# A change to a kernel

A Trainium2 kernel in Tile. Each change is traced through the code before it is run; then its result is given, and at the end why.

## The inputs

From the reference program:

~~~python
D_MODEL = 2048
BATCH = 1
SEQ = 256
DEPTH = 1
DEC_BATCH = 8
DEC_SEQ = 1
PAST_LEN = 2048
PAGE_SIZE = 128
D_MIX = D_MODEL
D_A = D_MIX // 2
D_B = D_MIX - D_A
H_A = 4
DK = D_A // H_A
DV = D_A // H_A
G_B = 8
CONV_W = 3
D_FF = 5504
CHUNK = 64
GATE_CAP = 15.0
EPS = 1e-6
D_IN_TOT = 4 * D_A + 2 * H_A + 3 * D_B
kernel_name = "hymba_mlstm_shortconv_macaron_step"
_drawn_inputs = setup_inputs
def setup_inputs(seed: int = 0) -> dict:
    key = jax.random.key(seed)
    ks = iter(jax.random.split(key, 32))
    f32 = jnp.float32
    def nrm(shape, scale):
        return jax.random.normal(next(ks), shape, f32) * scale
    def gain(shape):
        return 1.0 + nrm(shape, 0.05)
    b_in = jax.random.normal(next(ks), (DEPTH, H_A), f32) * 0.1
    b_fg = 3.0 + jax.random.normal(next(ks), (DEPTH, H_A), f32) * 0.1
    return {
        "x_prompt": nrm((BATCH, SEQ, D_MODEL), 1.0),
        "x_sample": nrm((DEC_BATCH, DEC_SEQ, D_MODEL), 1.0),
        "state_mlstm_C": nrm((DEPTH, DEC_BATCH, H_A, DK, DV), 0.1),
        "state_mlstm_n": nrm((DEPTH, DEC_BATCH, H_A, DK), 0.1),
        "state_mlstm_m": nrm((DEPTH, DEC_BATCH, H_A), 1.0),
        "state_conv": nrm((DEPTH, DEC_BATCH, CONV_W - 1, D_B), 1.0),
        "norm_ffn1": gain((DEPTH, D_MODEL)),
        "ffn1_gate": nrm((DEPTH, D_MODEL, D_FF), D_MODEL ** -0.5),
        "ffn1_up": nrm((DEPTH, D_MODEL, D_FF), D_MODEL ** -0.5),
        "ffn1_down": nrm((DEPTH, D_FF, D_MODEL), D_FF ** -0.5),
        "norm_mix": gain((DEPTH, D_MODEL)),
        "w_in": nrm((DEPTH, D_MODEL, D_IN_TOT), D_MODEL ** -0.5),
        "b_gates": jnp.concatenate([b_in, b_fg], axis=-1),
        "conv_w": nrm((DEPTH, CONV_W, D_B), CONV_W ** -0.5),
        "conv_b": nrm((DEPTH, D_B), 0.02),
        "norm_mlstm": gain((DEPTH, D_A)),
        "norm_conv": gain((DEPTH, D_B)),
        "w_out": nrm((DEPTH, D_MIX, D_MODEL), D_MIX ** -0.5),
        "norm_ffn2": gain((DEPTH, D_MODEL)),
        "ffn2_gate": nrm((DEPTH, D_MODEL, D_FF), D_MODEL ** -0.5),
        "ffn2_up": nrm((DEPTH, D_MODEL, D_FF), D_MODEL ** -0.5),
        "ffn2_down": nrm((DEPTH, D_FF, D_MODEL), D_FF ** -0.5),
        "norm_final": gain((D_MODEL,)),
    }
def setup_inputs(seed=0):
    import zlib
    import numpy as np
    out = dict(_drawn_inputs(seed))
    spreads = {}
    factors = {'conv_b': 4.82, 'norm_mlstm': 3.775, 'norm_ffn2': 3.65}
    for name, (base, spread) in spreads.items():
        noise = np.random.default_rng([zlib.crc32(name.encode()), seed]).standard_normal(out[name].shape)
        drawn = base * np.exp(spread * noise) if base else spread * noise
        out[name] = __import__('jax').numpy.asarray(drawn.astype(out[name].dtype))
    for name, factor in factors.items():
        out[name] = (out[name] * factor).astype(out[name].dtype)
    return out
~~~

## The kernel

This version passes the check below. Parts that the changes do not touch are left out, as marked.

~~~python
from contextlib import ExitStack
import concourse.bass as bass
import concourse.tile as tile
from concourse import mybir
from concourse.masks import make_identity
from concourse._compat import with_exitstack
F32 = mybir.dt.float32
F32R = mybir.dt.float32r
AF = mybir.ActivationFunctionType
ALU = mybir.AluOpType
D = 2048
KB = D // 128
SEQ = 256
NS = 8
T = SEQ + NS
DFF = 5504
NFB = DFF // 128
HALVES = (range(0, 22), range(22, NFB))
DA = 1024
NH = 4
HD = 256
EPS = 1e-6
CAP = 15.0
RS = {n: (2.0 * n) ** (-1.0 / 3.0) for n in (D, HD, 128)}
WK = 8
AHEAD = 3
WARM = 8
FIRST = [(0, 1), (1, 1)] + [(k, 2) for k in range(2, KB, 2)]
V_N1, V_MIX, V_N2, V_FIN = 0, 16, 32, 48
V_ML, V_NC, V_CB, V_CW = 64, 72, 80, 88
NV = 112
Q, K, V, O, GB, GC, XC = (8 * i for i in range(7))
def head_blocks(hd):
    return [p + 2 * hd + i for p in (Q, K, V) for i in range(2)]
def conv_blocks(cb):
    return [GC + cb, XC + cb, GB + cb]
MIX_ORDER = "h0 c0 c1 h1 c2 c3 h2 c4 c5 h3 c6 c7 o0 o1 o2 o3 o4 o5 o6 o7".split()
def mix_blocks(item):
    n = int(item[1])
    return {"h": head_blocks, "c": conv_blocks, "o": lambda ob: [O + ob]}[item[0]](n)
def weight_plan(a):
    plan = []
    def add(key, src, n, m=128):
        parts = -(-n // WK)
        cut = [n * i // parts for i in range(parts + 1)]
        for k0, k1 in zip(cut, cut[1:]):
            plan.append((key, src[:, k0:k1, :], k1 - k0, m, False))
    def ffn(layer, first):
        gu, d = a[f"w{layer}gu"], a[f"w{layer}d"]
        for half, blocks in enumerate(HALVES):
            for j in blocks:
                if j >= first:
                    add((layer, "g", j), gu[j, 0], KB)
                    add((layer, "u", j), gu[j, 1], KB)
            for db in range(KB):
                b0, b1 = blocks[0], blocks[-1] + 1
                add((layer, "d", half, db), d[db][:, b0:b1, :], b1 - b0)
    four = a["w1gu"][0:2].rearrange("j g p k m -> p (j g) k m")
    for k0, n in FIRST:
        plan.append(("four", four[:, :, k0 : k0 + n, :], 4 * n, 128, True))
    ffn("1", 2)
    add("gates", a["wg"], KB, 64)
    for item in MIX_ORDER:
        for b in mix_blocks(item):
            add(("in", b), a["win"][b], KB)
    for db in range(KB):
        add(("out", db), a["wout"][db], KB)
    ffn("2", 0)
    return plan
@with_exitstack
def hymba_step(ctx: ExitStack, tc: tile.TileContext, a: dict):
    nc = tc.nc
    PSUM = bass.MemoryType.PSUM
    const = ctx.enter_context(tc.tile_pool(name="const", bufs=1))
    hpool = ctx.enter_context(tc.tile_pool(name="hpool", bufs=1))
    xpool = ctx.enter_context(tc.tile_pool(name="xpool", bufs=1))
    wpool = ctx.enter_context(tc.tile_pool(name="wpool", bufs=3))
    tmp = ctx.enter_context(tc.tile_pool(name="tmp", bufs=2))
    psum = ctx.enter_context(tc.tile_pool(name="psum", bufs=4, space=PSUM))
    vecs = const.tile([128, NV], F32, name="vecs")
    h = []
    hpair = []
    for kb in range(0, KB, 2):
        t = hpool.tile([128, 2, T], F32, name=f"h{kb}", tag=f"h{kb}")
        hpair.append(t)
        h += [t[:, 0, :], t[:, 1, :]]
    bg = const.tile([64, 1], F32, name="bg")
    nc.gpsimd.dma_start(bg, a["bg"])
    ctx.enter_context(tc.manual_schedule())
    nc.scalar.dma_start(h[0], a["xt"][:, 0, :])
    nc.scalar.dma_start(vecs, a["vecs"])
    ones = const.tile([128, 128], F32, name="ones")
    nc.vector.memset(ones, 1.0)
    warm = const.tile([128, 1], F32, name="warm")
    nc.vector.memset(warm, 0.0)
    nc.scalar.copy(warm, warm)
    for _ in range(WARM):
        idle = psum.tile([128, 512], F32, tag="ps", name="idle", bufs=8)
        nc.tensor.matmul(idle[:, :128], ones, ones, start=True, stop=True)
    zeros = const.tile([128, SEQ], F32, name="zeros")
    nc.vector.memset(zeros, 0.0)
    eps = {}
    for n, s in RS.items():
        eps[n] = const.tile([128, 1], F32, name=f"eps{n}")
        nc.vector.memset(eps[n], EPS / (s * s))
    ident = const.tile([128, 128], F32, name="ident")
    make_identity(nc, ident)
    plan = weight_plan(a)
    ready = []
    def fetch():
        if not plan:
            return
        key, src, n, m, four = plan.pop(0)
        raw = wpool.tile([128, WK, 128], F32, tag="wraw", name="wraw", bufs=4)[:, :n, :m]
        dst = raw.rearrange("p (f k) m -> p f k m", f=4) if four else raw
        nc.sync.dma_start(dst, src)
        hi = wpool.tile([128, WK, 128], F32R, tag="whi", name="whi", bufs=AHEAD + 1)
        nc.scalar.copy(hi[:, :n, :m], raw)
        lo = wpool.tile([128, WK, 128], F32R, tag="wlo", name="wlo", bufs=AHEAD + 1)
        nc.vector.tensor_tensor(
            lo[:, :n, :m], raw, hi[:, :n, :m].bitcast(F32), op=ALU.subtract
        )
        ready.append((key, hi, lo, n))
    seq, agenda = [0], {}
    def at(delta, fn, *args):
        agenda.setdefault(int(seq[0]) + delta, []).append((fn, args))
    def tick(step=None):
        if step is None:
            seq[0] = int(seq[0]) + 1
        else:
            seq[0] += step
        for fn, args in agenda.pop(seq[0], []):
            fn(*args)
    def bank():
        return psum.tile([128, 512], F32, tag="ps", name="ps", bufs=8)
    def three(ps, wh, wl, xk, first, last):
        nc.tensor.matmul(ps, wh, xk[:, 0, :], start=first, stop=False)
        nc.tensor.matmul(ps, wh, xk[:, 1, :], start=False, stop=False)
        nc.tensor.matmul(ps, wl, xk[:, 0, :], start=False, stop=last)
    def product(key, x, order, m=128):
        tick()
        ps = bank()[:m, :T]
        k, half = 0, 0.5
        while k < len(order):
            while plan and len(ready) < AHEAD:
                fetch()
            got, hi, lo, n = ready.pop(0)
            assert got == key, (got, key)
            for i in range(n):
                three(
                    ps, hi[:, i, :m], lo[:, i, :m], x[order[k]], k == 0, k == len(order) - 1
                )
                k += 1
            fetch()
            tick(half)
            half = 0
        return ps
    def products4(x, ahead):
        ps = [bank()[:, :T] for _ in range(4)]
        ahead(FIRST[0])
        fetch()
        for g, (k0, n) in enumerate(FIRST):
            if g + 1 < len(FIRST):
                ahead(FIRST[g + 1])
                fetch()
            else:
                while len(ready) < AHEAD + 1:
                    fetch()
            _, hi, lo, _ = ready.pop(0)
            for k in range(n):
                for j in range(4):
                    three(
                        ps[j], hi[:, n * j + k, :], lo[:, n * j + k, :], x[k0 + k],
                        k0 + k == 0, k0 + k == KB - 1,
                    )
        return ps
    def t264(tag, bufs=2, p=128):
        return tmp.tile([p, T], F32, tag=tag, name=tag, bufs=bufs)
    def split(dst, src, gain=None):
        if gain is None:
            nc.scalar.copy(dst[:, 0, :], src)
            nc.vector.tensor_tensor(
                dst[:, 1, :], src, dst[:, 0, :].bitcast(F32), op=ALU.subtract
            )
        else:
            nc.scalar.activation(dst[:, 0, :], src, AF.Copy, scale=gain)
            nc.vector.scalar_tensor_tensor(
                dst[:, 1, :], src, gain, dst[:, 0, :].bitcast(F32),
                op0=ALU.mult, op1=ALU.subtract,
            )
    def rsqrt(out, ssum, n, later=False):
        s = RS[n]
        y = t264("rs_y", 1)
        w = ssum.shape[-1]
        nc.scalar.activation(
            y[:, :w], ssum, AF.Abs_reciprocal_sqrt, bias=eps[n], scale=1.0 / (n * s * s)
        )
        def newton():
            q = t264("rs_q", 1)
            nc.vector.scalar_tensor_tensor(
                q[:, :w], y[:, :w], -1.0, y[:, :w], op0=ALU.mult, op1=ALU.mult
            )
            nc.vector.scalar_tensor_tensor(
                q[:, :w], ssum, n * EPS, q[:, :w], op0=ALU.add, op1=ALU.mult
            )
            nc.vector.scalar_tensor_tensor(
                out, q[:, :w], 3.0 * n * s * s, y[:, :w], op0=ALU.add, op1=ALU.mult
            )
        if later:
            return newton
        newton()
    def column_sums(*src):
        ps = bank()[:, : src[0].shape[-1]]
        for i, s in enumerate(src):
            nc.tensor.matmul(ps, ones, s, start=(i == 0), stop=(i == len(src) - 1))
        return ps
    class Norm:
        def __init__(self, tag, col):
            self.tag, self.col, self.x, self.acc = tag, col, [None] * KB, None
        def block(self, kb, by_act=False):
            self.cut(kb)
            self.square(kb, by_act)
        def cut(self, kb):
            x = xpool.tile([128, 2, T], F32R, tag=f"x{kb}", name=f"x{self.tag}{kb}")
            split(x, h[kb], vecs[:, self.col + kb : self.col + kb + 1])
            self.x[kb] = x
            return x
        def square(self, kb, by_act=False):
            new = self.acc is None
            sq = t264("acc", 1) if new else t264("sq")
            if by_act:
                nc.scalar.activation(sq, h[kb], AF.Square)
            else:
                nc.gpsimd.tensor_tensor(sq, h[kb], h[kb], op=ALU.mult)
            if new:
                self.acc = sq
            else:
                nc.gpsimd.tensor_tensor(self.acc, self.acc, sq, op=ALU.add)
        def finish(self, *rest):
            self.r = t264("rstd", 1)
            rsqrt(self.r, column_sums(self.acc, *rest), D)
    def ffn(layer, norm, done, start=None):
        with tc.tile_pool(name=f"act_{norm.tag}", bufs=1) as apool:
            first = True
            for half, blocks in enumerate(HALVES):
                act = {}
                for i, j in enumerate(blocks):
                    if start is not None and j < 2:
                        if j == 0:
                            ps4 = start()
                        pg, pu = ps4[2 * j : 2 * j + 2]
                    else:
                        pg = product((layer, "g", j), norm.x, range(KB))
                        pu = None
                    if first:
                        norm.finish()
                        first = False
                    zg = t264("ta")
                    nc.vector.tensor_tensor(zg, pg, norm.r, op=ALU.mult)
                    sg = t264("tb")
                    nc.scalar.activation(sg, zg, AF.Silu)
                    if pu is None:
                        pu = product((layer, "u", j), norm.x, range(KB))
                    zu = t264("tc")
                    nc.vector.tensor_tensor(zu, pu, norm.r, op=ALU.mult)
                    nc.vector.tensor_tensor(zu, zu, sg, op=ALU.mult)
                    t = apool.tile([128, 2, T], F32R, tag=f"a{i}", name=f"a{i}")
                    split(t, zu)
                    act[j] = t
                for db in range(KB):
                    ps = product((layer, "d", half, db), act, list(blocks))
                    nc.vector.scalar_tensor_tensor(
                        h[db], ps, 0.5, h[db], op0=ALU.mult, op1=ALU.add
                    )
                    if half == 1:
                        done(db)
    n1 = Norm("1", V_N1)
    def ahead(part):
        k0, n = part
        if k0:
            nc.sync.dma_start(
                hpair[k0 // 2][:, k0 % 2 : k0 % 2 + n, :], a["xt"][:, k0 : k0 + n, :]
            )
        for kb in range(k0, k0 + n):
            n1.block(kb, kb % 2 == 0)
    nm = Norm("m", V_MIX)
    ffn("1", n1, nm.block, lambda: products4(n1.x, ahead))
    n2 = Norm("2", V_N2)
    mix(tc, a, nm, n2, h, dict(
        const=const, tmp=tmp, psum=psum, ident=ident, ones=ones, zeros=zeros, vecs=vecs, bg=bg,
        product=product, split=split, rsqrt=rsqrt, column_sums=column_sums, t264=t264,
        bank=bank, at=at, tick=tick,
    ))
    nf = Norm("f", V_FIN)
    def done(kb):
        gain = vecs[:, V_FIN + kb : V_FIN + kb + 1]
        if kb < KB - 1:
            nf.square(kb)
            nc.scalar.activation(h[kb], h[kb], AF.Copy, scale=gain)
        else:
            sq = t264("sq")
            nc.vector.tensor_tensor(sq, h[kb], h[kb], op=ALU.mult)
            nf.finish(sq)
            nc.scalar.activation(h[kb], h[kb], AF.Copy, scale=gain)
    ffn("2", n2, done)
    for kb in range(KB):
        nc.vector.tensor_tensor(h[kb], h[kb], nf.r, op=ALU.mult)
        if kb < 2:
            nc.sync.dma_start(a["yt"][:, kb, :], h[kb])
        elif kb % 2:
            nc.sync.dma_start(a["yt"][:, kb - 1 : kb + 1, :], hpair[kb // 2])
def mix(tc, a, nm, n2, h, e):
    nc = tc.nc
    const, tmp, psum, vecs, zeros, ones = (
        e["const"], e["tmp"], e["psum"], e["vecs"], e["zeros"], e["ones"])
    ident, bg = e["ident"], e["bg"]
    product, split, rsqrt, column_sums, t264 = (
        e["product"], e["split"], e["rsqrt"], e["column_sums"], e["t264"])
    bank, at, tick = e["bank"], e["at"], e["tick"]
    all_k = range(KB)
    def project(b, out=None, tag="ta"):
        ps = product(("in", b), nm.x, all_k)
        z = out if out is not None else t264(tag)
        nc.vector.tensor_tensor(z, ps, nm.r, op=ALU.mult)
        return z
    outer = ExitStack()
    keep = outer.enter_context(tc.tile_pool(name="keep", bufs=1))
    x3 = [None] * 16
    for cb in range(8):
        x3[8 + cb] = keep.tile([128, 2, T], F32R, tag=f"yb{cb}", name=f"yb{cb}")
    ha = [keep.tile([128, 2, T], F32, tag=f"ha{i}", name=f"ha{i}") for i in range(NH)]
    inner = ExitStack()
    mp = inner.enter_context(tc.tile_pool(name="mixp", bufs=1))
    psg = product("gates", nm.x, all_k, m=64)
    nm.finish()
    zg = t264("ta", p=64)
    nc.vector.tensor_tensor(zg, psg, nm.r[:64], op=ALU.mult)
    bg15 = const.tile([64, 1], F32, name="bg15")
    nc.vector.tensor_scalar_mul(bg15, bg, 1.0 / CAP)
    gl = mp.tile([64, T], F32, name="gl")
    la, lb, lc = (t264(tag, p=64) for tag in ("tb", "tc", "yc"))
    f = slice(32, 64)
    rows = mp.tile([8, 2 * HD + 2], F32, tag="r", name="rows")
    rows = rows[:4, : 2 * SEQ].rearrange("p (j t) -> p j t", j=2)
    drows = tc.dram_tile([4, 2, SEQ], F32, name="drows")
    icol = mp.tile([128, 2, 4], F32, name="icol")
    sm = mp.tile([8, 6, 4], F32, name="sm")
    mi, ms, si, wi, em, rd = (sm[:, i, :] for i in range(6))
    m0 = mp.tile([8, 4], F32, name="m0")
    nc.gpsimd.dma_start(m0, a["m0"])
    buf = mp.tile([128, 8, NS, 2], F32, name="buf")
    nc.gpsimd.dma_start(buf, a["conv0"])
    cvp = mp.tile([128, 8, 2], F32, name="cvp")
    cvs = mp.tile([128, 8, NS, 2], F32, name="cvs")
    def gates_cap():
        nc.scalar.activation(zg, zg, AF.Tanh, bias=bg15, scale=1.0 / CAP)
        nc.vector.tensor_scalar_mul(gl, zg, CAP)
        nc.scalar.activation(la[f], gl[f], AF.Abs)
        nc.scalar.activation(la[f], la[f], AF.Exp, scale=-1.0)
    def gates_log():
        nc.vector.tensor_scalar_add(lb[f], la[f], 2.0)
        nc.vector.reciprocal(lb[f], lb[f])
        nc.vector.tensor_tensor(la[f], la[f], lb[f], op=ALU.mult)
        nc.vector.tensor_tensor(lb[f], la[f], la[f], op=ALU.mult)
        nc.vector.tensor_scalar_mul(lc[f], lb[f], 1.0 / 15.0)
    def gates_series():
        for n in (13, 11, 9, 7, 5, 3):
            nc.vector.scalar_tensor_tensor(
                lc[f], lc[f], 1.0 / n, lb[f], op0=ALU.add, op1=ALU.mult
            )
    def gates_rows():
        nc.vector.scalar_tensor_tensor(lc[f], lc[f], 1.0, la[f], op0=ALU.add, op1=ALU.mult)
        nc.vector.tensor_scalar_min(lb[f], gl[f], 0.0)
        nc.vector.scalar_tensor_tensor(gl[f], lc[f], -2.0, lb[f], op0=ALU.mult, op1=ALU.add)
        nc.vector.tensor_copy(rows[:, 0, :], gl[32:36, :SEQ])
        nc.vector.tensor_tensor_scan(
            rows[:, 1, :], rows[:, 0, :], gl[0:4, :SEQ], 0.0, op0=ALU.add, op1=ALU.max
        )
        nc.gpsimd.dma_start(drows, rows)
        nc.gpsimd.dma_start(a["m_p"], rows[:, 1, SEQ - 1 : SEQ])
    def gates_by_token():
        pst = bank()
# ... lines 383 to 390 left out
        gs = mp.tile([8, 64], F32, name="gs")
# ... lines 392 to 397 left out
        nc.scalar.activation(em, ms, AF.Exp, scale=-1.0)
# ... lines 399 to 401 left out
    class Head:
        def __init__(self, hd):
            self.hd = hd
            self.n = mp.tile([8, HD], F32, tag="n", name="n")
# ... lines 406 to 412 left out
            for n, b in enumerate(head_blocks(hd)):
                t = mp.tile([128, T], F32, tag=f"qkv{n}", name="qkv", bufs=2)
# ... lines 415 to 437 left out
        def load_decays(self):
            self.bc = mp.tile([128, 2, SEQ], F32, tag="bc", name="bc", bufs=1)
            nc.gpsimd.dma_start(self.bc, drows[self.hd].partition_broadcast(128))
        def mask_log_f(self):
            self.ex = []
            for sb in range(2):
                w = SEQ - 128 * sb
                x = mp.tile([128, w], F32, tag=f"ex{sb}", name="ex", bufs=2)
                nc.gpsimd.affine_select(
                    x, self.bc[:, 0, 128 * sb :], pattern=[[1, w]], compare_op=ALU.is_gt,
                    fill=0.0, base=0, channel_multiplier=-1,
                )
                self.ex.append(x)
        def decays(self):
            for sb, x in enumerate(self.ex):
                w = SEQ - 128 * sb
                nc.vector.tensor_tensor_scan(
                    x, x, zeros[:, :w], icol[:, sb, self.hd : self.hd + 1],
                    op0=ALU.add, op1=ALU.add,
                )
                nc.vector.tensor_tensor(x, x, self.bc[:, 1, 128 * sb :], op=ALU.subtract)
        def decays_exp(self):
            for x in self.ex:
                nc.scalar.activation(x, x, AF.Exp)
            self.emb = mp.tile([128, SEQ], F32, tag="emb", name="emb", bufs=2)
            nc.scalar.activation(self.emb, self.bc[:, 1, :], AF.Exp, scale=-1.0)
        def mask_decays(self):
            for sb, x in enumerate(self.ex):
                nc.gpsimd.affine_select(
                    x, x, pattern=[[1, SEQ - 128 * sb]], compare_op=ALU.is_ge,
                    fill=0.0, base=0, channel_multiplier=-1,
                )
        def scores(self):
            self.ps = ps = bank()
            for sb in range(2):
                w = SEQ - 128 * sb
                for i in range(2):
                    nc.tensor.matmul(
                        ps[:, 256 * sb : 256 * sb + w],
                        self.k[i][:, 128 * sb : 128 * sb + 128], self.q[i][:, 128 * sb : SEQ],
                        start=(i == 0), stop=(i == 1),
                    )
        def weigh(self):
            self.p = []
            for sb in range(2):
                w = SEQ - 128 * sb
                t = mp.tile([128, w], F32, tag=f"p{sb}", name="p")
                nc.vector.scalar_tensor_tensor(
                    t, self.ps[:, 256 * sb : 256 * sb + w], 1.0 / 16.0, self.ex[sb],
                    op0=ALU.mult, op1=ALU.mult,
                )
                self.p.append(t)
        def by_token(self):
            self.pk, self.pv = pk, pv = bank(), bank()
            for sb in range(2):
                for i in range(2):
                    c = slice(256 * sb + 128 * i, 256 * sb + 128 * i + 128)
                    s = slice(128 * sb, 128 * sb + 128)
                    nc.tensor.transpose(pk[:, c], self.k[i][:, s], ident)
                    nc.tensor.transpose(pv[:, c], self.v[i][:, s], ident)
        def keys_values(self):
            pk, pv = self.pk, self.pv
            self.vt = vt = mp.tile([128, 2, HD + 1], F32, tag="vt", name="vt")
            nc.gpsimd.memset(vt[:, :, HD : HD + 1], 1.0)
            self.kt = kt = mp.tile([128, 2, HD], F32, tag="kt", name="kt")
            for sb in range(2):
                w = SEQ - 128 * sb
                nc.vector.tensor_scalar(
                    kt[:, sb, :], pk[:, 256 * sb : 256 * sb + 256],
                    self.ex[sb][:, w - 1 : w], 1.0 / 16.0, op0=ALU.mult, op1=ALU.mult,
                )
            nc.scalar.copy(vt[:, :, :HD], pv.rearrange("p (s c) -> p s c", s=2))
# ... lines 510 to 522 left out
        def size(self):
            self.den = mp.tile([128, SEQ], F32, tag="den", name="den")
            nc.scalar.activation(self.den, self.pd[:, :SEQ], AF.Abs)
        def invert(self):
            nc.vector.tensor_tensor(self.den, self.den, self.emb, op=ALU.max)
            nc.vector.reciprocal(self.den, self.den)
        def divide(self):
            for eb in range(2):
                nc.vector.tensor_tensor(
                    ha[self.hd][:, eb, :SEQ], self.pn[:, 256 * eb : 256 * eb + 256], self.den,
                    op=ALU.mult,
                )
        def state(self):
            self.pc = []
            for db in range(2):
                pc = bank()
                self.pc.append(pc)
                for sb in range(2):
                    nc.tensor.matmul(
                        pc[:, : HD + 1], self.kt[:, sb, 128 * db : 128 * db + 128],
                        self.vt[:, sb, :], start=(sb == 0), stop=(sb == 1),
                    )
        def keep_state(self):
            co = mp.tile([128, 2, HD + 1], F32, tag="co", name="co")
            for db, pc in enumerate(self.pc):
                nc.scalar.copy(co[:, db, :], pc[:, : HD + 1])
            nc.gpsimd.dma_start(a["c_p"][:, self.hd], co)
        def samples(self):
            self.pq = pq = bank()
            for i in range(2):
                nc.tensor.transpose(
                    pq[:8, 128 * i : 128 * i + 128], self.q[i][:, SEQ:T], ident
                )
                nc.tensor.transpose(
                    pq[:8, 256 + 128 * i : 384 + 128 * i], self.k[i][:, SEQ:T], ident
                )
        def sample_vectors(self):
            hd, pq = self.hd, self.pq
            self.vs = vs = mp.tile([128, 2, NS], F32, tag="vs", name="vs", bufs=2)
            for i in range(2):
                nc.gpsimd.tensor_copy(vs[:, i, :], self.v[i][:, SEQ:T])
            r = mp.tile([8, 2 * HD + 2], F32, tag="r", name="r")
# ... lines 565 to 573 left out
            junk = mp.tile([128, HD], F32, tag="jk", name="jk")[:8]
# ... lines 575 to 586 left out
        def sample_state(self, n):
            c = mp.tile([128, 2, 2, HD], F32, tag="cs", name="cs", bufs=3)
            nc.gpsimd.dma_start(
                c, a["c0"][2 * n : 2 * n + 2, self.hd].rearrange("b p e d -> p b e d")
            )
            self.c.append(c)
        def sample_rows(self, n):
            rb = mp.tile([128, 2, 2 * HD + 2], F32, tag="rb", name="rb", bufs=3)
            nc.gpsimd.dma_start(rb, self.dr[2 * n : 2 * n + 2].partition_broadcast(128))
            self.rb.append(rb)
        def sample_update(self, n):
            rb, c = self.rb[n], self.c[n]
            for b in range(2):
                wk = rb[:, b, HD : 2 * HD]
                vk = mp.tile([128, HD], F32, tag="vk", name="vk", bufs=2)
# ... lines 602 to 608 left out
                for eb, add in enumerate((vk, wk)):
                    nc.gpsimd.tensor_tensor(c[:, b, eb], c[:, b, eb], add, op=ALU.add)
        def sample_output(self, n):
            rb, c = self.rb[n], self.c[n]
            nc.gpsimd.dma_start(
                a["c_s"][2 * n : 2 * n + 2, self.hd].rearrange("b p e d -> p b e d"), c
            )
            num = mp.tile([128, 2, 2], F32, tag="num", name="num", bufs=2)
            jk = mp.tile([128, HD], F32, tag="jk", name="jk", bufs=1)
# ... lines 618 to 623 left out
            for eb in range(2):
                nc.vector.tensor_tensor(
                    ha[self.hd][:, eb, SEQ + 2 * n : SEQ + 2 * n + 2], num[:, eb, :],
                    rb[:, :, 2 * HD + 1], op=ALU.mult,
                )
        def squares(self):
            x = ha[self.hd]
            self.sq, sq1 = t264("rs"), t264("rs_q", 1)
            for i, t in enumerate((self.sq, sq1)):
                nc.gpsimd.tensor_tensor(t, x[:, i, :], x[:, i, :], op=ALU.mult)
            nc.gpsimd.tensor_tensor(self.sq, self.sq, sq1, op=ALU.add)
        def norm(self):
            self.rs = t264("rs")
            self.newton = rsqrt(self.rs, column_sums(self.sq), HD, later=True)
        def scale(self):
            self.newton()
            x, rs = ha[self.hd], self.rs
            for i in range(2):
                nc.vector.tensor_tensor(x[:, i, :], x[:, i, :], rs, op=ALU.mult)
    class Conv:
        def __init__(self, cb):
            self.cb = cb
            self.zc = project(GC + cb, tag="ta")
            self.zx = project(XC + cb, tag="tb")
            at(1, self.inputs)
            at(1.5, self.first_tap)
            at(2, self.other_taps)
            at(3, self.gated)
            at(3.5, self.square)
            at(4, self.sums)
            at(4.5, self.scale)
            at(5, self.high)
            at(5.5, self.low)
            self.zb = project(GB + cb, tag="tc")
        def inputs(self):
            cb, zc, zx = self.cb, self.zc, self.zx
            self.u = u = mp.tile([128, SEQ + 2 + 3 * NS], F32, tag="u", name="u", bufs=2)
            us = u[:, SEQ + 2 :].rearrange("p (b j) -> p b j", j=3)
            nc.gpsimd.memset(u[:, 0:2], 0.0)
            nc.vector.tensor_tensor(u[:, 2 : SEQ + 2], zc[:, :SEQ], zx[:, :SEQ], op=ALU.mult)
            nc.gpsimd.tensor_copy(us[:, :, 0:2], buf[:, cb])
            nc.vector.tensor_tensor(us[:, :, 2], zc[:, SEQ:], zx[:, SEQ:], op=ALU.mult)
            nc.gpsimd.tensor_copy(cvp[:, cb, :], u[:, SEQ : SEQ + 2])
            nc.gpsimd.tensor_copy(cvs[:, cb], us[:, :, 1:3])
            self.y = y = t264("yc")
            self.taps = (
                (y[:, :SEQ], lambda j: u[:, j : j + SEQ]),
                (y[:, SEQ:], lambda j: us[:, :, j]),
            )
        def col(self, j):
            return vecs[:, V_CW + 8 * j + self.cb : V_CW + 8 * j + self.cb + 1]
        def first_tap(self):
            bias = vecs[:, V_CB + self.cb : V_CB + self.cb + 1]
            for dst, tap in self.taps:
                nc.scalar.activation(dst, tap(0), AF.Identity, bias=bias, scale=self.col(0))
        def other_taps(self):
            for dst, tap in self.taps:
                for j in (1, 2):
                    nc.vector.scalar_tensor_tensor(
                        dst, tap(j), self.col(j), dst, op0=ALU.mult, op1=ALU.add
                    )
        def gated(self):
            y = self.y
            nc.vector.tensor_tensor(y, y, self.zb, op=ALU.mult)
        def square(self):
            self.sq = t264("sq")
            nc.scalar.activation(self.sq, self.y, AF.Square)
        def sums(self):
            self.rs = t264("rs")
            self.newton = rsqrt(self.rs, column_sums(self.sq), 128, later=True)
        def scale(self):
            self.newton()
            col = vecs[:, V_NC + self.cb : V_NC + self.cb + 1]
            nc.vector.scalar_tensor_tensor(
                self.y, self.y, col, self.rs, op0=ALU.mult, op1=ALU.mult
            )
        def high(self):
            nc.scalar.copy(x3[8 + self.cb][:, 0, :], self.y)
        def low(self):
            t = x3[8 + self.cb]
            nc.vector.tensor_tensor(
                t[:, 1, :], self.y, t[:, 0, :].bitcast(F32), op=ALU.subtract
            )
    def gate(ob):
        zo = project(O + ob, tag="ta")
        so = t264("tb")
        nc.scalar.activation(so, zo, AF.Sigmoid)
        t = ha[ob // 2][:, ob % 2, :]
        nc.vector.scalar_tensor_tensor(
            t, t, vecs[:, V_ML + ob : V_ML + ob + 1], so, op0=ALU.mult, op1=ALU.mult
        )
    last = len(MIX_ORDER) - 2
    for item in MIX_ORDER[:last]:
        {"h": Head, "c": Conv, "o": gate}[item[0]](int(item[1]))
    nc.gpsimd.dma_start(a["conv_p"], cvp)
    nc.gpsimd.dma_start(a["conv_s"], cvs)
    inner.close()
    with tc.tile_pool(name="x3a", bufs=1, reuse_waits="tile") as x3p:
        def cut(ob):
            x3[ob] = x3p.tile([128, 2, T], F32R, tag=f"xa{ob}", name=f"xa{ob}")
            split(x3[ob], ha[ob // 2][:, ob % 2, :])
        tail = [int(item[1]) for item in MIX_ORDER[last:]]
        for ob in range(8):
            if ob not in tail:
                at(1 + 0.5 * (ob // 2), cut, ob)
        for ob in tail:
            gate(ob)
            cut(ob)
        order = list(range(8, 16)) + list(range(8))
        for db in range(KB):
            ps = product(("out", db), x3, order)
            nc.vector.tensor_tensor(h[db], h[db], ps, op=ALU.add)
            n2.block(db)
    outer.close()
def _f(x):
    import numpy as np
    return np.ascontiguousarray(x)
def _blocks(w, cols=128):
    k, n = w.shape
    return _f(w.reshape(k // 128, 128, n // cols, cols).transpose(2, 1, 0, 3))
def _cols(v):
    return v.reshape(-1, 128).T
def kernel(**inputs):
    import numpy as np
    import concourse.bacc as bacc
    from concourse.bass_utils import run_bass_kernel_spmd
    i = {k: np.asarray(v) for k, v in inputs.items()}
    arrays = {}
    x = np.concatenate([i["x_prompt"].reshape(SEQ, D), i["x_sample"].reshape(NS, D)], 0)
    arrays["xt"] = _f(x.T.reshape(KB, 128, T).transpose(1, 0, 2))
    for n in "12":
        g, u = _blocks(i[f"ffn{n}_gate"][0]), _blocks(i[f"ffn{n}_up"][0])
# ... lines 756 to 762 left out
    arrays["win"] = _blocks(np.concatenate([w[:, :g0], w[:, c0:]], 1))
    order = list(range(8, 16)) + list(range(8))
    wo = i["w_out"][0].reshape(KB, 128, D)[order].reshape(D, D)
    arrays["wout"] = _blocks(wo)
    bg = np.zeros((64, 1), w.dtype)
    bg[0:4, 0], bg[32:36, 0] = i["b_gates"][0, :4], i["b_gates"][0, 4:]
    arrays["bg"] = bg
    arrays["vecs"] = _f(np.concatenate(
        [_cols(i["norm_ffn1"][0]), _cols(i["norm_mix"][0]), _cols(i["norm_ffn2"][0]),
         _cols(i["norm_final"]), _cols(i["norm_mlstm"][0]), _cols(i["norm_conv"][0]),
# ... lines 773 to 778 left out
    outs = {
        "yt": (128, KB, T), "c_p": (128, NH, 2, HD + 1), "m_p": (NH, 1), "conv_p": (128, 8, 2),
        "c_s": (NS, NH, 128, 2, HD), "n_s": (NS, NH, HD), "m_s": (NS, NH),
        "conv_s": (128, 8, NS, 2),
# ... lines 783 to 785 left out
    for name, arr in arrays.items():
        feed[f"in_{name}"] = arr
        aps[name] = nc.dram_tensor(f"in_{name}", arr.shape, F32, kind="ExternalInput").ap()
    for name, shape in outs.items():
        aps[name] = nc.dram_tensor(f"out_{name}", shape, F32, kind="ExternalOutput").ap()
# ... lines 791 to 810 left out
~~~

## The check

Each version is built for the chip and then run in the instruction-level simulator with its race detector on. The run must end, and the outputs must be finite and agree with the reference within bounds. A version can fail by a data race, a semaphore race, a deadlock, NaN or inf, wrong values, a read of memory that it has not written, or a refusal by the build. The simulator fills memory that was never written with NaN and refuses most reads of bytes that still belong to an earlier tile. Tile gives a tile its slot at its first write; tiles of one tag take their slots in the order in which the code first writes them, while other ready work may be reordered; a deadlock over slots is found when the kernel is built. The race detector takes semaphore waits and drains, with what follows from them, as order. Queue order serves between TensorE's matmuls and transposes, except in the row-tile case below; on another engine it does not order a compute instruction's write after an earlier compute instruction's read, whatever the distance. It also counts as data races, when nothing orders them, two engines on one PSUM bank and 32-partition quadrant, reads included; two matmuls from different row tiles of one tiling mode into one bank and quadrant; and two Pool instructions in which different Q7 cores both read or both write the same 16 partitions, the cores being counted from each operand's start partition. A wait on an engine's compute instruction covers its earlier compute instructions. Most reads of SBUF or PSUM bytes last written under another tensor's name are refused, padding included.

## Change 1, to the kernel above

~~~diff
--- before.py
+++ after.py
@@ -6,6 +6,7 @@
 from concourse._compat import with_exitstack
 F32 = mybir.dt.float32
 F32R = mybir.dt.float32r
+F16 = mybir.dt.float16
 AF = mybir.ActivationFunctionType
 ALU = mybir.AluOpType
 D = 2048
@@ -21,10 +22,14 @@
 HD = 256
 EPS = 1e-6
 CAP = 15.0
-RS = {n: (2.0 * n) ** (-1.0 / 3.0) for n in (D, HD, 128)}
 WK = 8
-AHEAD = 3
 WARM = 8
+SW, SX, S3 = 2.0**14, 2.0**8, 2.0**8
+SA = {"1": 2.0**9, "2": 2.0**7}
+SEEN = 16
+SUMS = (2.0**20, 2.0**60)
+SQUARES = (2.0, 2.0**29)
+NSTAT = 320
 FIRST = [(0, 1), (1, 1)] + [(k, 2) for k in range(2, KB, 2)]
 V_N1, V_MIX, V_N2, V_FIN = 0, 16, 32, 48
 V_ML, V_NC, V_CB, V_CW = 64, 72, 80, 88
@@ -67,10 +72,22 @@
         add(("out", db), a["wout"][db], KB)
     ffn("2", 0)
     return plan
+def hymba_step(tc: tile.TileContext, a: dict):
+    with tc.tile_pool(name="verdict", bufs=1) as pool:
+        bad = pool.tile([1, 1], mybir.dt.int32, name="bad")
+        step(tc, a, bad)
+        again = tc.nc.values_load(bad, min_val=0, max_val=1)
+    with tc.If(again > 0):
+        step(tc, a)
 @with_exitstack
-def hymba_step(ctx: ExitStack, tc: tile.TileContext, a: dict):
+def step(ctx: ExitStack, tc: tile.TileContext, a: dict, bad=None):
     nc = tc.nc
     PSUM = bass.MemoryType.PSUM
+    half_size = bad is not None
+    PART = F16 if half_size else F32R
+    sw, sx, s3 = (SW, SX, S3) if half_size else (1.0, 1.0, 1.0)
+    sa = SA if half_size else {"1": 1.0, "2": 1.0}
+    AHEAD = 5 if half_size else 3
     const = ctx.enter_context(tc.tile_pool(name="const", bufs=1))
     hpool = ctx.enter_context(tc.tile_pool(name="hpool", bufs=1))
     xpool = ctx.enter_context(tc.tile_pool(name="xpool", bufs=1))
@@ -99,27 +116,43 @@
         nc.tensor.matmul(idle[:, :128], ones, ones, start=True, stop=True)
     zeros = const.tile([128, SEQ], F32, name="zeros")
     nc.vector.memset(zeros, 0.0)
-    eps = {}
-    for n, s in RS.items():
-        eps[n] = const.tile([128, 1], F32, name=f"eps{n}")
-        nc.vector.memset(eps[n], EPS / (s * s))
+    rs, eps = {}, {}
+    for n, g in ((D, 1.0 / (sw * sx)), (D, 1.0), (HD, 1.0), (128, 1.0)):
+        rs[n, g] = s = (g / (2.0 * n)) ** (1.0 / 3.0)
+        eps[n, g] = const.tile([128, 1], F32, name=f"eps{n}_{g}")
+        nc.vector.memset(eps[n, g], EPS / (s * s))
+    gains = vecs
+    if half_size:
+        gains = const.tile([128, V_FIN], F32, name="gains")
+        nc.vector.tensor_scalar_mul(gains, vecs[:, :V_FIN], sx)
     ident = const.tile([128, 128], F32, name="ident")
     make_identity(nc, ident)
     plan = weight_plan(a)
     ready = []
+    def high(dst, src, scale=1.0):
+        if half_size or not isinstance(scale, float):
+            nc.scalar.activation(dst, src, AF.Copy, scale=scale)
+        else:
+            nc.scalar.copy(dst, src)
+    def low(dst, src, hi, scale=1.0):
+        hi = hi if half_size else hi.bitcast(F32)
+        if half_size or not isinstance(scale, float):
+            nc.vector.scalar_tensor_tensor(
+                dst, src, scale, hi, op0=ALU.mult, op1=ALU.subtract
+            )
+        else:
+            nc.vector.tensor_tensor(dst, src, hi, op=ALU.subtract)
     def fetch():
         if not plan:
             return
         key, src, n, m, four = plan.pop(0)
-        raw = wpool.tile([128, WK, 128], F32, tag="wraw", name="wraw", bufs=4)[:, :n, :m]
+        raw = wpool.tile([128, WK, 128], F32, tag="wraw", name="wraw", bufs=AHEAD + 1)[:, :n, :m]
         dst = raw.rearrange("p (f k) m -> p f k m", f=4) if four else raw
         nc.sync.dma_start(dst, src)
-        hi = wpool.tile([128, WK, 128], F32R, tag="whi", name="whi", bufs=AHEAD + 1)
-        nc.scalar.copy(hi[:, :n, :m], raw)
-        lo = wpool.tile([128, WK, 128], F32R, tag="wlo", name="wlo", bufs=AHEAD + 1)
-        nc.vector.tensor_tensor(
-            lo[:, :n, :m], raw, hi[:, :n, :m].bitcast(F32), op=ALU.subtract
-        )
+        hi = wpool.tile([128, WK, 128], PART, tag="whi", name="whi", bufs=AHEAD + 1)
+        high(hi[:, :n, :m], raw, sw)
+        lo = wpool.tile([128, WK, 128], PART, tag="wlo", name="wlo", bufs=AHEAD + 1)
+        low(lo[:, :n, :m], raw, hi[:, :n, :m], sw)
         ready.append((key, hi, lo, n))
     seq, agenda = [0], {}
     def at(delta, fn, *args):
@@ -176,24 +209,66 @@
         return ps
     def t264(tag, bufs=2, p=128):
         return tmp.tile([p, T], F32, tag=tag, name=tag, bufs=bufs)
-    def split(dst, src, gain=None):
-        if gain is None:
-            nc.scalar.copy(dst[:, 0, :], src)
-            nc.vector.tensor_tensor(
-                dst[:, 1, :], src, dst[:, 0, :].bitcast(F32), op=ALU.subtract
-            )
-        else:
-            nc.scalar.activation(dst[:, 0, :], src, AF.Copy, scale=gain)
-            nc.vector.scalar_tensor_tensor(
-                dst[:, 1, :], src, gain, dst[:, 0, :].bitcast(F32),
-                op0=ALU.mult, op1=ALU.subtract,
-            )
-    def rsqrt(out, ssum, n, later=False):
-        s = RS[n]
+    def split(dst, src, scale):
+        high(dst[:, 0, :], src, scale)
+        low(dst[:, 1, :], src, dst[:, 0, :], scale)
+    stat = squares = None
+    stats, norms, verdicts = [], [], []
+    if half_size:
+        stat = const.tile([128, NSTAT], F32, name="stat")
+        nc.gpsimd.memset(stat, 2.0 * SUMS[0])
+        squares = const.tile([128, 8], F32, name="squares")
+    def watch(ps, rows=None):
+        if half_size:
+            j = len(stats)
+            stats.append(j)
+            for r in rows or [slice(0, 128)]:
+                nc.vector.tensor_reduce(
+                    stat[r, j : j + 1], ps[r, T - SEEN : T], axis=mybir.AxisListType.X,
+                    op=ALU.add, apply_absolute_value=True,
+                )
+    def watch_norm(ssum):
+        if half_size:
+            j = 2 * len(norms)
+            norms.append(j)
+            for i, op in enumerate((ALU.min, ALU.add)):
+                nc.vector.tensor_reduce(
+                    squares[:, j + i : j + i + 1], ssum, axis=mybir.AxisListType.X, op=op
+                )
+    def judge(x, bounds, turn=None):
+        n = x.shape[-1]
+        ok = tmp.tile([128, NSTAT], F32, tag="ok", name="ok", bufs=1)[:, :n]
+        nc.vector.tensor_scalar(ok, x, bounds[0], None, op0=ALU.is_ge)
+        nc.vector.scalar_tensor_tensor(
+            ok, x, bounds[1], ok, op0=ALU.is_le, op1=ALU.mult
+        )
+        if turn is not None:
+            nc.vector.tensor_scalar(
+                ok[:, turn], ok[:, turn], -1.0, 1.0, op0=ALU.mult, op1=ALU.add
+            )
+        all_ok = const.tile([128, 1], F32, name=f"verdict{len(verdicts)}")
+        nc.vector.tensor_reduce(all_ok, ok, axis=mybir.AxisListType.X, op=ALU.min)
+        verdicts.append(all_ok)
+    def try_overflow():
+        w = const.tile([128, 2, 128], F16, name="w_over")
+        x = const.tile([128, 2, SEEN], F16, name="x_over")
+        one = ones[:, :SEEN]
+        for which in range(2):
+            for t, src, scale in ((w, ones, 1e9 if which == 0 else 1.0),
+                                  (x, one, 1e9 if which == 1 else 1.0)):
+                split(t, src, scale)
+            ps = bank()[:, T - SEEN : T]
+            three(ps, w[:, 0, :], w[:, 1, :], x, True, True)
+            nc.vector.tensor_reduce(
+                stat[:, which : which + 1], ps, axis=mybir.AxisListType.X, op=ALU.add,
+                apply_absolute_value=True,
+            )
+    def rsqrt(out, ssum, n, g=1.0, later=False):
+        s = rs[n, g]
         y = t264("rs_y", 1)
         w = ssum.shape[-1]
         nc.scalar.activation(
-            y[:, :w], ssum, AF.Abs_reciprocal_sqrt, bias=eps[n], scale=1.0 / (n * s * s)
+            y[:, :w], ssum, AF.Abs_reciprocal_sqrt, bias=eps[n, g], scale=1.0 / (n * s * s)
         )
         def newton():
             q = t264("rs_q", 1)
@@ -221,8 +296,8 @@
             self.cut(kb)
             self.square(kb, by_act)
         def cut(self, kb):
-            x = xpool.tile([128, 2, T], F32R, tag=f"x{kb}", name=f"x{self.tag}{kb}")
-            split(x, h[kb], vecs[:, self.col + kb : self.col + kb + 1])
+            x = xpool.tile([128, 2, T], PART, tag=f"x{kb}", name=f"x{self.tag}{kb}")
+            split(x, h[kb], gains[:, self.col + kb : self.col + kb + 1])
             self.x[kb] = x
             return x
         def square(self, kb, by_act=False):
@@ -236,9 +311,12 @@
                 self.acc = sq
             else:
                 nc.gpsimd.tensor_tensor(self.acc, self.acc, sq, op=ALU.add)
-        def finish(self, *rest):
+        def finish(self, *rest, last=False):
             self.r = t264("rstd", 1)
-            rsqrt(self.r, column_sums(self.acc, *rest), D)
+            self.ssum = column_sums(self.acc, *rest)
+            rsqrt(self.r, self.ssum, D, 1.0 if last else 1.0 / (sw * sx))
+            if not last:
+                at(2, watch_norm, self.ssum)
     def ffn(layer, norm, done, start=None):
         with tc.tile_pool(name=f"act_{norm.tag}", bufs=1) as apool:
             first = True
@@ -257,6 +335,7 @@
                         first = False
                     zg = t264("ta")
                     nc.vector.tensor_tensor(zg, pg, norm.r, op=ALU.mult)
+                    watch(pg)
                     sg = t264("tb")
                     nc.scalar.activation(sg, zg, AF.Silu)
                     if pu is None:
@@ -264,17 +343,22 @@
                     zu = t264("tc")
                     nc.vector.tensor_tensor(zu, pu, norm.r, op=ALU.mult)
                     nc.vector.tensor_tensor(zu, zu, sg, op=ALU.mult)
-                    t = apool.tile([128, 2, T], F32R, tag=f"a{i}", name=f"a{i}")
-                    split(t, zu)
+                    t = apool.tile([128, 2, T], PART, tag=f"a{i}", name=f"a{i}")
+                    split(t, zu, sa[layer])
+                    watch(pu)
                     act[j] = t
                 for db in range(KB):
                     ps = product((layer, "d", half, db), act, list(blocks))
                     nc.vector.scalar_tensor_tensor(
-                        h[db], ps, 0.5, h[db], op0=ALU.mult, op1=ALU.add
+                        h[db], ps, 0.5 / (sw * sa[layer]), h[db], op0=ALU.mult, op1=ALU.add
                     )
                     if half == 1:
                         done(db)
+                    watch(ps)
     n1 = Norm("1", V_N1)
+    if half_size:
+        stats += [0, 1]
+        at(8, try_overflow)
     def ahead(part):
         k0, n = part
         if k0:
@@ -289,7 +373,8 @@
     mix(tc, a, nm, n2, h, dict(
         const=const, tmp=tmp, psum=psum, ident=ident, ones=ones, zeros=zeros, vecs=vecs, bg=bg,
         product=product, split=split, rsqrt=rsqrt, column_sums=column_sums, t264=t264,
-        bank=bank, at=at, tick=tick,
+        bank=bank, at=at, tick=tick, watch=watch, high=high, low=low, PART=PART, s3=s3,
+        out_scale=1.0 / (sw * s3),
     ))
     nf = Norm("f", V_FIN)
     def done(kb):
@@ -300,8 +385,14 @@
         else:
             sq = t264("sq")
             nc.vector.tensor_tensor(sq, h[kb], h[kb], op=ALU.mult)
-            nf.finish(sq)
+            nf.finish(sq, last=True)
             nc.scalar.activation(h[kb], h[kb], AF.Copy, scale=gain)
+    early = []
+    def judge_early():
+        early.append(len(stats))
+        judge(stat[:, : early[0]], SUMS, slice(0, 2))
+    if half_size:
+        at(2 * NFB + 2 * KB - 8, judge_early)
     ffn("2", n2, done)
     for kb in range(KB):
         nc.vector.tensor_tensor(h[kb], h[kb], nf.r, op=ALU.mult)
@@ -309,6 +400,18 @@
             nc.sync.dma_start(a["yt"][:, kb, :], h[kb])
         elif kb % 2:
             nc.sync.dma_start(a["yt"][:, kb - 1 : kb + 1, :], hpair[kb // 2])
+    if half_size:
+        watch_norm(nf.ssum)
+        judge(stat[:, early[0] : len(stats)], SUMS)
+        judge(squares, SQUARES)
+        ps = bank()[:1, :1]
+        for i, v in enumerate(verdicts):
+            nc.tensor.matmul(
+                ps, v, ones[:, :1], start=(i == 0), stop=(i == len(verdicts) - 1)
+            )
+        some = const.tile([1, 1], F32, name="some")
+        nc.vector.tensor_scalar(some, ps, 128.0 * len(verdicts) - 0.5, None, op0=ALU.is_lt)
+        nc.vector.tensor_copy(bad, some)
 def mix(tc, a, nm, n2, h, e):
     nc = tc.nc
     const, tmp, psum, vecs, zeros, ones = (
@@ -317,17 +420,19 @@
     product, split, rsqrt, column_sums, t264 = (
         e["product"], e["split"], e["rsqrt"], e["column_sums"], e["t264"])
     bank, at, tick = e["bank"], e["at"], e["tick"]
+    watch, high, low, PART = e["watch"], e["high"], e["low"], e["PART"]
     all_k = range(KB)
     def project(b, out=None, tag="ta"):
         ps = product(("in", b), nm.x, all_k)
         z = out if out is not None else t264(tag)
         nc.vector.tensor_tensor(z, ps, nm.r, op=ALU.mult)
+        watch(ps)
         return z
     outer = ExitStack()
     keep = outer.enter_context(tc.tile_pool(name="keep", bufs=1))
     x3 = [None] * 16
     for cb in range(8):
-        x3[8 + cb] = keep.tile([128, 2, T], F32R, tag=f"yb{cb}", name=f"yb{cb}")
+        x3[8 + cb] = keep.tile([128, 2, T], PART, tag=f"yb{cb}", name=f"yb{cb}")
     ha = [keep.tile([128, 2, T], F32, tag=f"ha{i}", name=f"ha{i}") for i in range(NH)]
     inner = ExitStack()
     mp = inner.enter_context(tc.tile_pool(name="mixp", bufs=1))
@@ -335,6 +440,7 @@
     nm.finish()
     zg = t264("ta", p=64)
     nc.vector.tensor_tensor(zg, psg, nm.r[:64], op=ALU.mult)
+    watch(psg, [slice(0, 4), slice(32, 36)])
     bg15 = const.tile([64, 1], F32, name="bg15")
     nc.vector.tensor_scalar_mul(bg15, bg, 1.0 / CAP)
     gl = mp.tile([64, T], F32, name="gl")
@@ -650,10 +756,10 @@
             at(2, self.other_taps)
             at(3, self.gated)
             at(3.5, self.square)
-            at(4, self.sums)
-            at(4.5, self.scale)
-            at(5, self.high)
-            at(5.5, self.low)
+            at(4.5, self.sums)
+            at(5, self.scale)
+            at(5.5, self.high)
+            at(6, self.low)
             self.zb = project(GB + cb, tag="tc")
         def inputs(self):
             cb, zc, zx = self.cb, self.zc, self.zx
@@ -698,12 +804,10 @@
                 self.y, self.y, col, self.rs, op0=ALU.mult, op1=ALU.mult
             )
         def high(self):
-            nc.scalar.copy(x3[8 + self.cb][:, 0, :], self.y)
+            high(x3[8 + self.cb][:, 0, :], self.y, e["s3"])
         def low(self):
             t = x3[8 + self.cb]
-            nc.vector.tensor_tensor(
-                t[:, 1, :], self.y, t[:, 0, :].bitcast(F32), op=ALU.subtract
-            )
+            low(t[:, 1, :], self.y, t[:, 0, :], e["s3"])
     def gate(ob):
         zo = project(O + ob, tag="ta")
         so = t264("tb")
@@ -720,8 +824,8 @@
     inner.close()
     with tc.tile_pool(name="x3a", bufs=1, reuse_waits="tile") as x3p:
         def cut(ob):
-            x3[ob] = x3p.tile([128, 2, T], F32R, tag=f"xa{ob}", name=f"xa{ob}")
-            split(x3[ob], ha[ob // 2][:, ob % 2, :])
+            x3[ob] = x3p.tile([128, 2, T], PART, tag=f"xa{ob}", name=f"xa{ob}")
+            split(x3[ob], ha[ob // 2][:, ob % 2, :], e["s3"])
         tail = [int(item[1]) for item in MIX_ORDER[last:]]
         for ob in range(8):
             if ob not in tail:
@@ -732,8 +836,11 @@
         order = list(range(8, 16)) + list(range(8))
         for db in range(KB):
             ps = product(("out", db), x3, order)
-            nc.vector.tensor_tensor(h[db], h[db], ps, op=ALU.add)
+            nc.vector.scalar_tensor_tensor(
+                h[db], ps, e["out_scale"], h[db], op0=ALU.mult, op1=ALU.add
+            )
             n2.block(db)
+            watch(ps)
     outer.close()
 def _f(x):
     import numpy as np
~~~

### Trace

1. Hunks in order.
 - Imports and constants: `F16` added; `RS` and the global `AHEAD` removed; scales and bounds added.
 - `hymba_step`: runs `step(tc, a, bad)`, loads `bad`, then runs `step(tc, a)` under `tc.If`.
 - `step` head: `PART`, scales, `AHEAD` 5 or 3.
 - `rs`/`eps` keyed by (n, g); new `gains`.
 - `high`/`low`; `fetch` with `AHEAD + 1` slots for `wraw`, `whi`, `wlo`.
 - `split`, `stat` [128,320], `squares` [128,8], `watch`, `watch_norm`, `judge`, `try_overflow`, `rsqrt`.
 - `Norm` and `ffn`: F16 tiles, `watch` on PSUM, descaled residual.
 - `at(8, try_overflow)`, `judge_early`, final verdict matmuls into one bank.
 - `mix`: `PART` tiles, watches, Conv hooks from `sums` onward half a tick later, scaled `out` product.

2. Are all names bound? `AHEAD` is local to `step` and read by the closures `fetch`, `product` and `products4`. `Conv.high` calls `high(...)`; a method body skips class scope, so it finds the local of `mix`. The parameter `step` of `tick(step=None)` shadows the function `step` only inside `tick`. `RS` has no printed reader left. Names hold.

3. Weight slots. Per partition, the old total is 3 tags × 4 slots × 4096 B = 49152. The half-size run has 6×4096 + 6×2048 + 6×2048 = 49152, and the fallback 49152. In `product`, five are ready, one is popped, its matmuls are emitted, and one is fetched, so at most six slots are needed. In `products4` the first trip has two ready and pops one; the last fills `ready` to 6, current one included. Six slots serve.

4. SBUF space. The half-size run shrinks `x*` by 16×1056 B and `yb*` by 8×1056 B, and adds stat 1280, ok 1280, gains 192, w_over 512, x_over 64 and small columns. It is smaller. The fallback is the tight one, in bytes: const 2688, h 16896, x 33792, w 49152, tmp 16×1056 = 16896, giving 119424; keep 12×2112 = 25344; printed mixp tags about 64400, of which cs is 12288, rb 12384 and qkv 12672. That is about 209200 against about 208 KiB. The fallback adds one padded eps column, 32 B, and the `verdict` pool closes before `tc.If`. The hidden tags are not visible, but 32 B more is unlikely to matter.

5. `stat` width. Start 2; each ffn 43+43+32 = 118, twice 236; gates 1; project 24+24+8 = 56; out 16. Total 311, the last index 310, below 320. `squares`: norms 1, m, 2 and f give columns 0..7, and all eight are written before `judge(squares, SQUARES)`. The first three come through `at(2, ...)`, for example from seq 0 to key 2; the last is called directly.

6. Gates rows: `watch(psg, [slice(0, 4), slice(32, 36)])` leaves the other rows at the memset value 2^21, inside (2^20, 2^60). Are the remaining columns at risk? Sixteen absolute values scaled by 2^22 or 2^23 sit well above 2^20 with O(0.1–1) products. A miss would only start the fallback.

7. When does `judge_early` run? Its delta is 2·43+32−8 = 110 of the 118 products of ffn 2, so it fires. `early[0]` then cuts the later slice, which is nonempty. The `ok` tag has one slot: its last reader, the min reduce, precedes the next first write.

8. rsqrt algebra. y = s·r; q = −n·s²; out = (−n·s² + 3n·s²)·s·r = 2n·s³·r = g·r. With g = 2^-22 this removes sw·sx from a product. The last norm uses g = 1. Down: 0.5/(sw·sa). Out: 1/(sw·s3). All scales cancel.

9. Do real values fit in F16 (65504)? Weights: 0.022·5.5·2^14 is about 2000. x: `norm_ffn2` near 3.65, |h| about 12, times 256 is about 13000. ffn1 activations: about 20·512 = 10240. ffn2: roughly 13.3·13·128 is about 22000. Conv/mLSTM parts: at most about 16·4.3·256 = 17600. The high plus low pair keeps about 22 bits. No value error appears.

10. Conv hooks. `rs_y` has one slot: `sums` writes it at 4.5 and `newton` reads it at 5. If a Head's `norm` fell between them, the second `rs_y` would wait on a later reader. Conv against Conv is clear, with starts three products apart. Head hook times are in the omitted part of `__init__`; not guessed. For c7, `low` comes eight ticks after its start, and o5 is at nine, so it precedes `inner.close()`. `yc` for c0 lives from S+3 to S+8 and for c1 from S+6 to S+11; c2 needs one at S+15. Two slots suffice.

11. PSUM. `nf.ssum` stays live across the output loop, with only the verdict bank after it. `nm.ssum` is live for two products. Eight banks carry this. `watch` is a VectorE read of fp32 PSUM, legal per the Trainium skill's PSUM page, with one PSUM input. Tile orders it with TensorE reuse.

12. `try_overflow`, at tick 8 of the first ffn. First trip, which = 0: `split(w, ones, 1e9)`. `high` runs `nc.scalar.activation(dst, src, AF.Copy, scale=scale)` into F16. The value 1e9 exceeds 65504. Does the cast yield inf or a clamp? With IEEE conversion the high part is inf; `low` then computes 1e9·1 − inf = −inf.

13. `three(ps, w[:, 0, :], w[:, 1, :], x, True, True)`: inf·1 = inf; the low half of x is 1−1 = 0, so inf·0 = NaN; −inf·1 joins. `ps` is NaN, and `tensor_reduce` puts NaN in `stat[:, 0]`. Second trip, which = 1: the same with x, so `stat[:, 1]` is NaN.

14. Is that harmless downstream? `is_ge` and `is_le` on NaN give 0, `turn` maps 0 to 1, and the min is 1. The verdict is 128 per vector, three vectors sum to 384, and `is_lt` 383.5 is 0, so `bad` = 0. The outputs stay finite. With clamping, the sum would be about 128·2·65504·16 = 2.7e8, inside the bounds; `turn` makes it 0 and the F32R fallback runs, also correct. The Trainium skill does not say which way the F16 cast goes. So outputs are sound either way, but inf and NaN are actual instruction results in the inf case, and the check names NaN or inf as a failure.

15. The second `step` inside `tc.If` re-enters `manual_schedule` and redraws every tile. All outputs are written anew from unmodified inputs. `bad` is int32, written by `tensor_copy` before `values_load`. Nothing printed forbids it.

16. Weighing. Arithmetic, slots, counts and ordering close. What stands is `split(t, src, scale)` with 1e9 into F16: it creates inf, then NaN, on every schedule in the main path, early in ffn 1. If the simulator tolerates non-finite intermediates, the version passes. Lesser risks are the hidden Head timings on `rs_y` and the large conditional body. The forecast is a stop on a non-finite intermediate value.

Verdict before the run: it produces NaN or inf (chance of passing: 45 in 100).

### Result

The version produced NaN or inf.

~~~text
NonfiniteError: the PE array's copy of I-1029's weights has 16384 nonfinite elements, 100%
~~~

## Trying a fix

Steps 12 and 13 found it: the 16384 nonfinite weights, 100%, are the 128 by 128 high half of `w_over`, made by 1e9. I-1029 is likely the first matmul of `three`. The probe needs finite operands whose sum still misses `SUMS`.

~~~diff
--- before.py
+++ after.py
@@ -250,11 +250,11 @@
         nc.vector.tensor_reduce(all_ok, ok, axis=mybir.AxisListType.X, op=ALU.min)
         verdicts.append(all_ok)
-    def try_overflow():
+    def try_underflow():
         w = const.tile([128, 2, 128], F16, name="w_over")
         x = const.tile([128, 2, SEEN], F16, name="x_over")
         one = ones[:, :SEEN]
         for which in range(2):
-            for t, src, scale in ((w, ones, 1e9 if which == 0 else 1.0),
-                                  (x, one, 1e9 if which == 1 else 1.0)):
+            for t, src, scale in ((w, ones, 1e-9 if which == 0 else 1.0),
+                                  (x, one, 1e-9 if which == 1 else 1.0)):
                 split(t, src, scale)
             ps = bank()[:, T - SEEN : T]
@@ -359,5 +359,5 @@
     if half_size:
         stats += [0, 1]
-        at(8, try_overflow)
+        at(8, try_underflow)
     def ahead(part):
         k0, n = part
~~~

F16 rounds 1e-9 to zero in both halves, so each probe sum is 0, below 2^20; `turn` makes that a pass and `bad` stays 0. The probe now exercises the lower bound, not the overflowing cast; both bounds still judge real data. Slots and bytes are unchanged. A later fault in the hidden Head timings or the large `tc.If` body may still show. Chance of passing: 77 in 100.

The patched version passed the check.

The pass confirms that the probe's inf was the fault. The patched version was not run on a chip. The patch cures the fault but gives up the overflow test: two operands of ones would already sum to 128 · 16 = 2048, below 2^20, so the new probe shows nothing about the cast. Where the cast clamps, an overflow of real data could leave its sum inside `SUMS`, and nothing would then start the rerun. The forecast's "`bad` stays 0" is not shown by the run, since a rerun under `tc.If` could pass too.

## Why change 1 failed

The message supplies the rule: the check stops on a matmul's nonfinite weights in the PE array, whatever later code does with the result. Before the change no printed line made such a value on purpose, and the F32R weights were unscaled. By the code, if a comparison with NaN gives 0, a NaN sum gives `ok` 0, turned to 1; a clamped sum starts the rerun; and neither enters an output. The probe was not run on a chip.

The trace in hindsight. The forecast was right. Steps 12 and 13 decided it; the result settles their open question, since the simulator's cast gave nonfinite weights.

Step 6 is false in "scaled by 2^22 or 2^23": the down products of ffn 2 carry 2^14 · 2^7 = 2^21. Step 4's "adds one padded eps column" is also wrong: in the fallback `1.0 / (sw * sx)` is 1.0, so both entries for `D` have the same key and the same name, and they share one slot. Its "const 2688" stands, with `bg15` and three eps columns counted.

Step 9's magnitudes are estimates. Steps 4 and 10 met left-out mix and Head lines, and step 15 rests on unseen builder behaviour. The early stop does not settle step 9's magnitudes, but the patched version passed with the F16 scales, the Conv times and the `tc.If` rerun in place.

To carry over. When a change can overflow a narrow dtype, in a self-test or in real data, follow the value into the matmul operands: this check stops on nonfinite weights even where later comparisons would discard the result.
